# A change to a kernel

A Trainium2 kernel in Tile for eight cores. Each change is traced through the code before it is run; then its result is given, and at the end why.

## The inputs

From the reference program:

~~~python
D_MODEL = 1024
BATCH = 1
SEQ = 256
DEPTH = 2
GRID_W = 64
NA_HEADS = 16
NA_HEAD_DIM = D_MODEL // NA_HEADS
WIN_H = 8
WIN_W = 16
GQA_Q_HEADS = 16
GQA_KV_HEADS = 4
GQA_HEAD_DIM = D_MODEL // GQA_Q_HEADS
ROPE_THETA = 10000.0
Q_BLOCK = 128
D_FF = D_MODEL * 7 // 2
N_EXPERTS = 8
TOP_K = 2
EPS = 1e-6
N_EVEN = (DEPTH + 1) // 2
N_ODD = DEPTH // 2
kernel_name = "hybrid_natten_axial_gqa_moe_encoder"
_drawn_inputs = setup_float32
def setup_float32(seed: int = 0) -> dict:
    key = jax.random.key(0)
    ks = jax.random.split(key, 16)
    f32 = jnp.float32
    D = D_MODEL
    nq = GQA_Q_HEADS * GQA_HEAD_DIM
    nkv = GQA_KV_HEADS * GQA_HEAD_DIM
    def w(k, shape, fan_in):
        return jax.random.normal(k, shape, f32) * (fan_in ** -0.5)
    return {
        "x": jax.random.normal(ks[0], (BATCH, SEQ, D), f32),
        "norm_g": 1.0 + 0.05 * jax.random.normal(ks[1], (DEPTH, 4, D), f32),
        "na_w_qkv": w(ks[2], (N_EVEN, D, 3 * NA_HEADS * NA_HEAD_DIM), D),
        "na_rpb": 0.02 * jax.random.normal(ks[3], (N_EVEN, NA_HEADS, 2 * WIN_H - 1, 2 * WIN_W - 1), f32),
        "na_w_o": w(ks[4], (N_EVEN, NA_HEADS * NA_HEAD_DIM, D), NA_HEADS * NA_HEAD_DIM),
        "gqa_w_qkv": w(ks[5], (N_ODD, D, nq + 2 * nkv), D),
        "gqa_q_norm": 1.0 + 0.05 * jax.random.normal(ks[6], (N_ODD, GQA_HEAD_DIM), f32),
        "gqa_k_norm": 1.0 + 0.05 * jax.random.normal(ks[7], (N_ODD, GQA_HEAD_DIM), f32),
        "gqa_w_o": w(ks[8], (N_ODD, nq, D), nq),
        "ffn_w_gate": w(ks[9], (N_EVEN, D, D_FF), D),
        "ffn_w_up": w(ks[10], (N_EVEN, D, D_FF), D),
        "ffn_w_down": w(ks[11], (N_EVEN, D_FF, D), D_FF),
        "moe_w_router": w(ks[12], (N_ODD, D, N_EXPERTS), D),
        "moe_w_gate": w(ks[13], (N_ODD, N_EXPERTS, D, D_FF), D),
        "moe_w_up": w(ks[14], (N_ODD, N_EXPERTS, D, D_FF), D),
        "moe_w_down": w(ks[15], (N_ODD, N_EXPERTS, D_FF, D), D_FF),
    }
def setup_float32(seed=0):
    import zlib
    import numpy as np
    out = dict(_drawn_inputs(seed))
    spreads = {}
    factors = {}
    for name, (base, spread) in spreads.items():
        noise = np.random.default_rng([zlib.crc32(name.encode()), seed]).standard_normal(out[name].shape)
        drawn = base * np.exp(spread * noise) if base else spread * noise
        out[name] = __import__('jax').numpy.asarray(drawn.astype(out[name].dtype))
    for name, factor in factors.items():
        out[name] = (out[name] * factor).astype(out[name].dtype)
    return out
def setup_inputs():
    return {k: jnp.asarray(v).astype(jnp.bfloat16) for k, v in setup_float32(0).items()}
~~~

## The kernel

This version passes the check below. Lines that stand in the diff are not repeated here, as marked.

~~~python
import numpy as np
import concourse.bass as bass
from concourse import mybir
F32 = mybir.dt.float32
F16 = mybir.dt.float16
BF16 = mybir.dt.bfloat16
U32 = mybir.dt.uint32
ALU = mybir.AluOpType
ACTF = mybir.ActivationFunctionType
AX = mybir.AxisListType
EPS = 1e-6
HS = 0.125
CAP = 256
ALL = ("core_a", "core_b", "hbm")
# ... lines 15 to 22 stand in the diff
        "moe_w_gate": (None, ALL, None, None),
        "moe_w_up": (None, ALL, None, None),
        "moe_w_down": (None, ALL, None, None),
# ... lines 26 to 34 stand in the diff
    c = p % 64
    cs = np.clip(c - 8, 0, 48)
    j = np.arange(64)
    ok = (j[None] >= cs[:, None]) & (j[None] < cs[:, None] + 16)
    flip = (p // 64) * 64 + 63 - p % 64
    mask = np.where(ok, 3e38, -1e30).astype(np.float32)[flip]
    half = np.arange(16, dtype=np.float32) / 16.0
    freqs = (10000.0 ** (-half)).astype(np.float32)
# ... lines 43 to 49 stand in the diff
            cos[:, uu, o:o + 16] = np.cos(ang)
            cos[:, uu, o + 16:o + 32] = np.cos(ang)
            sin[:, uu, o:o + 16] = -np.sin(ang)
            sin[:, uu, o + 16:o + 32] = np.sin(ang)
    f32c = np.concatenate([same, ident, cos.reshape(128, 128), sin.reshape(128, 128),
                           np.broadcast_to(np.arange(8, dtype=np.float32), (128, 8))], 1)
    lowc = np.concatenate([ident, tri, ones, iotam], 1)
    return f32c, lowc, mask
def kernel(tc, ins, outs):
    nc = tc.nc
    out = outs[0]
    f32c, lowc, maskc = _consts()
    f32_d = nc.inline_tensor(f32c.astype(np.float32), name="cf32")
# ... lines 63 to 71 stand in the diff
        big = es.enter_context(tc.sbuf_pool(name="big", bufs=14))
        work = es.enter_context(tc.sbuf_pool(name="work", bufs=1))
        psum = es.enter_context(tc.psum_pool(name="ps", bufs=8))
        def K(shape, dt, name):
            return keep.tile(shape, dt, name=name)
        def W(shape, dt, name, tag=None):
            return work.tile(shape, dt, name=name, tag=tag or name)
        def L(shape, dt, name):
# ... lines 80 to 98 stand in the diff
        cosc = cf[:, 256:384].rearrange("p (u d) -> p u d", u=2)
# ... lines 100 to 188 stand in the diff
            return f"{s}{cnt[0]}"
        def rstd_of(src, eps=EPS):
            junk = W([128, 256], BF16, "junk")
            ss = W([128, 1], F32, nm("ss"))
            nc.scalar.activation(junk[:], src, ACTF.Square, accum_out=ss[:])
            ps = PS([128, 1], F32, nm("pss"))
            nc.tensor.matmul(ps[:], lhsT=same, rhs=ss[:], start=True, stop=True)
            ms = W([128, 1], F32, nm("ms"))
            nc.vector.tensor_scalar(ms[:], ps[:], eps, None, ALU.add)
            rs = W([128, 1], F32, nm("rs"))
            nc.gpsimd.tensor_tensor(rs[:], ms[:], nhalf[:], ALU.pow)
            return rs
        def normed(h, rs, gi, dt, name):
            f = W([128, 256], dt, name)
            nc.vector.scalar_tensor_tensor(f[:], h, rs[:], gb[:, gi, :], ALU.mult, ALU.mult)
            return f
        def transposed(f, ident, dt, name):
            ps = PS([128, 2, 128], dt, nm("pt"))
# ... lines 207 to 249 stand in the diff
            hn = W([128, 256], dt, hname)
# ... lines 251 to 335 stand in the diff
            moe_w(mg, i, "moe_w_gate", "mg")
            moe_w(mu, i, "moe_w_up", "mu")
        for i in range(7):
            moe_d(i)
        hid = W([128, 4, 256], F16, "hid", "t2a")
        for fc in range(4):
            gp = PS([128, 256], F32, nm("gp"))
# ... lines 343 to 368 stand in the diff
        nc.scalar.copy(v1[:], qp[:, :, 192:256])
        sm = W([128, 6], F32, "sm")
        nc.vector.tensor_reduce(sm[:], sq[:].rearrange("p u (h d) -> p (u h) d", d=64), AX.X, ALU.add)
        sme = W([128, 6], F32, "sme")
        nc.vector.tensor_scalar(sme[:], sm[:], 1.0 / 64.0, EPS, ALU.mult, ALU.add)
        rq = W([128, 6], F32, "rq")
        nc.gpsimd.tensor_tensor(rq[:], sme[:], nhalf[:].to_broadcast([128, 6]), ALU.pow)
        A = W([128, 2, 192], F32, "ropeA", "r0")
        B = W([128, 2, 192], F32, "ropeB", "r1")
        nc.vector.tensor_tensor(A[:], qp[:, :, 0:192], Tc[:].rearrange("p u h d -> p u (h d)"), ALU.mult)
        for f_ in range(2):
            for u in range(2):
                bvw = B[:, u].rearrange("p (q f e) -> p q f e", f=2, e=16)
                qvw = qp[:, u, 0:192].rearrange("p (q f e) -> p q f e", f=2, e=16)
                tvw = Ts[:, u].rearrange("p h d -> p (h d)").rearrange("p (q f e) -> p q f e", f=2, e=16)
                nc.vector.tensor_tensor(bvw[:, :, f_], qvw[:, :, 1 - f_], tvw[:, :, f_], ALU.mult)
        nc.vector.tensor_tensor(A[:], A[:], B[:], ALU.add)
        qkr = W([128, 2, 256], F16, "qkr")
        Av = A[:].rearrange("p u (h d) -> p u h d", d=64)
        rv = rq[:].rearrange("p (u h) -> p u h", u=2)
        for u in range(2):
            nc.vector.tensor_tensor(qkr[:, u, 0:192].rearrange("p (h d) -> p h d", d=64), Av[:, u], rv[:, u].unsqueeze(2).to_broadcast([128, 3, 64]), ALU.mult)
            nc.vector.tensor_copy(qkr[:, u, 192:256], qkr[:, u, 128:192])
        tq = PS([128, 2, 2, 128], F16, "tq")
        for u in range(2):
            for s in range(2):
                nc.tensor.transpose(tq[:, s, u], qkr[:, u, s * 128:(s + 1) * 128], id16)
# ... lines 396 to 437 stand in the diff
        pos = W([128, 2], F32, "pos")
        nc.vector.scalar_tensor_tensor(pos[:], sel[:], -1024.0, pp[:], ALU.mult, ALU.add)
        def expert(base, C):
            oh = W([128, 2, C], F16, "oh", "P0")
            for u in range(2):
                nc.vector.tensor_scalar(oh[:, u], iotam[:, base:base + C], pos[:, u:u + 1], None, ALU.is_equal)
            fg = W([128, 8, C], F16, "fg")
            for hf in range(4):
                gps = PS([128, 2, C], F32, nm("gps"))
# ... lines 447 to 453 stand in the diff
                nc.vector.tensor_scalar(ohg[:, u], iotam[:, base:base + C], pos[:, u:u + 1], gcol[:, u:u + 1], ALU.is_equal, ALU.mult)
            hidm = W([128, 28, C], F16, "hidm")
            Y = [[PS([128, 512], F32, nm("Y")) for _ in range(2)] for _ in range(2)]
            def down(gi):
                for f4 in range(4):
                    fc = gi * 4 + f4
                    for m in range(2):
                        for n in range(2):
                            nc.tensor.matmul(Y[m][n][:], lhsT=hidm[:, fc, m * 128:(m + 1) * 128], rhs=md[gi][:, f4, n * 512:(n + 1) * 512], start=(fc == 0), stop=(fc == 27))
            for gi in range(7):
                for q in range(2):
                    gp = PS([128, 2, C], F32, nm("mgp"))
                    up = PS([128, 2, C], F32, nm("mup"))
                    for ps, w in ((gp, mg[gi]), (up, mu[gi])):
# ... lines 468 to 474 stand in the diff
                if gi:
                    down(gi - 1)
            down(6)
            ys = W([128, 2, 1024], F16, "ys")
            sc = W([128, 2, 256], F16, "sc")
            for m in range(2):
# ... lines 481 to 487 stand in the diff
            for u in range(2):
                for n in range(2):
# ... lines 490 to 499 stand in the diff
~~~

## The check

Each version is built for the chip and then run in the instruction-level simulator with its race detector on. The run must end, and the outputs must be finite and agree with the reference within bounds. A version can fail by a data race, a semaphore race, a deadlock, NaN or inf, wrong values, a read of memory that it has not written, or a refusal by the build. The simulator fills memory that was never written with NaN and refuses most reads of bytes that still belong to an earlier tile. Tile gives a tile its slot at its first write; tiles of one tag take their slots in the order in which the code first writes them, while other ready work may be reordered; a deadlock over slots is found when the kernel is built.

## Change 1, to the kernel above

~~~diff
--- before.py
+++ after.py
@@ -15,8 +15,6 @@
 def input_shard_spec():
     return {
         "na_rpb": (None, ALL, None, None),
-        "na_w_o": (None, ALL, None),
-        "gqa_w_o": (None, ALL, None),
         "ffn_w_gate": (None, None, ALL),
         "ffn_w_up": (None, None, ALL),
         "ffn_w_down": (None, ALL, None),
@@ -26,9 +24,8 @@
     }
 def _consts():
     p = np.arange(128)
-    u, b, t = p // 64, (p // 16) % 4, p % 16
     ident = np.eye(128, dtype=np.float32)
-    same = ((u[:, None] == u[None]) & (t[:, None] == t[None])).astype(np.float32) / 1024.0
+    same = (p[:, None] % 32 == p[None] % 32).astype(np.float32) / 1024.0
     tri = (p[:, None] < p[None]).astype(np.float32)
     ones = np.ones((128, 128), np.float32)
     iotam = np.broadcast_to(np.arange(256, dtype=np.float32) - 1024.0, (128, 256))
@@ -43,7 +40,8 @@
     cos = np.zeros((128, 2, 64), np.float32)
     sin = np.zeros((128, 2, 64), np.float32)
     for uu in range(2):
-        tok = uu * 128 + p
+        m = uu * 128 + p
+        tok = ((m // 16) % 2) * 128 + (m // 32) * 16 + m % 16
         for blk, pos in ((0, tok // 64), (1, tok % 64)):
             ang = pos[:, None].astype(np.float32) * freqs[None]
             o = blk * 32
@@ -63,9 +61,10 @@
     low_d = nc.inline_tensor(lowc.astype(np.float16), name="cf16")
     import ml_dtypes
     esel = np.zeros((128, 128), np.float32)
-    esel[:4] = (np.arange(4)[:, None] == ((np.arange(128) // 16) % 4)[None])
+    esel[:4] = (np.arange(4)[:, None] == (np.arange(128) // 32)[None])
     bfc = np.concatenate([np.eye(128, dtype=np.float32)[(np.arange(128) // 64) * 64 + 63 - np.arange(128) % 64], maskc, esel], 1).astype(ml_dtypes.bfloat16)
     bf_d = nc.inline_tensor(bfc, name="cbf16")
+    eye_d = nc.inline_tensor(np.broadcast_to(np.arange(8, dtype=np.float32), (128, 8)).copy(), name="ceye")
     from contextlib import ExitStack
     with ExitStack() as es:
         keep = es.enter_context(tc.sbuf_pool(name="keep", bufs=1))
@@ -80,19 +79,29 @@
             return big.tile(shape, dt, name=name, tag="L")
         def PS(shape, dt, name):
             return psum.tile(shape, dt, name=name, tag="b")
+        rA = L([128, 2, 8, 256], F16, "rA")
+        rB = L([128, 2, 8, 256], F16, "rB")
+        R1, R3, R5, R7 = rA[:, 0], rA[:, 1], rB[:, 0], rB[:, 1]
+        rO1 = K([128, 8, 32], F16, "rO1")
+        rO2 = K([128, 8, 32], F16, "rO2")
+        rY1 = K([128, 8, 256], F16, "rY1")
+        rY2 = K([128, 8, 256], F16, "rY2")
+        rF = K([128, 2048], F16, "rF")
+        rZ = K([128, 2048], BF16, "rZ")
+        cc = es.enter_context(tc.collective(
+            replica_groups=[list(range(8))],
+            shared_outs=[t[:] for t in (rA, rB, rO1, rO2, rY1, rY2, rZ)], sems=10))
+        nhalf = K([128, 1], F32, "nhalf")
+        nc.gpsimd.memset(nhalf[:], -0.5)
         pid = nc.sync.partition_id()
-        r12 = L([128, 2, 8, 256], F16, "r12")
-        r34 = L([128, 2, 8, 256], F16, "r34")
-        r56 = L([128, 2, 8, 256], F16, "r56")
-        r7 = K([128, 2048], F16, "r7")
-        r8 = K([128, 2], F32, "r8")
-        r9 = K([128, 8, 256], F16, "r9")
-        r10 = K([128, 2048], BF16, "r10")
+        pidA = nc.scalar.partition_id()
         xs = K([128, 256], BF16, "xs")
-        for u in range(2):
-            nc.sync.dma_start(
-                out=xs[u * 64:(u + 1) * 64, :],
-                in_=ins["x"][0, bass.ds(pid * 16 + u * 128, 16), :].rearrange("t (b c) -> b t c", c=256))
+        x3 = ins["x"][0].rearrange("(u s) c -> u s c", u=2)
+        for b in range(4):
+            q, pv = (nc.sync, pid) if b % 2 == 0 else (nc.scalar, pidA)
+            q.dma_start(
+                out=xs[b * 32:(b + 1) * 32, :],
+                in_=x3[:, bass.ds(pv * 16, 16), b * 256:(b + 1) * 256])
         cf = K([128, 520], F32, "cf")
         nc.scalar.dma_start(out=cf[:], in_=f32_d[:, :])
         same, idf = cf[:, 0:128], cf[:, 128:256]
@@ -100,89 +109,91 @@
         sinc = cf[:, 384:512].rearrange("p (u d) -> p u d", u=2)
         iota8 = cf[:, 512:520]
         gb = K([128, 8, 256], BF16, "gb")
-        def load_g(lo, n):
-            for u in range(2):
-                nc.scalar.dma_start(
-                    out=gb[u * 64:(u + 1) * 64, lo, :],
-                    in_=bass.AP(ins["norm_g"], lo * 1024, [[256, 4], [0, 16], [1, 256]]))
-        load_g(0, 1)
+        nc.scalar.dma_start(out=gb[:, 0, :], in_=bass.AP(ins["norm_g"], 0, [[256, 4], [0, 32], [1, 256]]))
         cl = K([128, 640], F16, "cl")
-        nc.scalar.dma_start(out=cl[:], in_=low_d[:, :])
+        nc.sync.dma_start(out=cl[:], in_=low_d[:, :])
         id16, tri, ones, iotam = cl[:, 0:128], cl[:, 128:256], cl[:, 256:384], cl[:, 384:640]
+        cb = K([128, 320], BF16, "cb")
+        nc.sync.dma_start(out=cb[:], in_=bf_d[:, :])
+        idb, maskt = cb[:, 0:128], cb[:, 128:192]
+        def wload(dst, src, nh):
+            n = dst.shape[1] // nh
+            for hh in range(nh):
+                nc.sync.dma_start(out=dst[:, hh * n:(hh + 1) * n], in_=src[:, hh * n:(hh + 1) * n])
         naw = L([128, 8, 384], BF16, "naw")
         for s in range(3):
             nc.sync.dma_start(
                 out=naw[:, :, s * 128:(s + 1) * 128],
                 in_=ins["na_w_qkv"][0, :, bass.ds(pid * 128 + s * 1024, 128)].rearrange("(k p) n -> p k n", p=128))
-        cb = K([128, 320], BF16, "cb")
-        nc.scalar.dma_start(out=cb[:], in_=bf_d[:, :])
-        idb, maskt = cb[:, 0:128], cb[:, 128:192]
-        bias = K([128, 2, 2, 4, 64], BF16, "bias")
-        for u in range(2):
-            for r2 in range(2):
-                for h in range(2):
-                    r = 2 * u + r2
-                    nc.scalar.dma_start(
-                        out=bias[r2 * 64:(r2 + 1) * 64, h, u],
-                        in_=bass.AP(ins["na_rpb"], h * 465 + (7 - r) * 31 - 48, [[1, 64], [31, 4], [1, 64]]))
-        nawo = K([128, 1024], BF16, "nawo")
-        nc.sync.dma_start(out=nawo[:], in_=ins["na_w_o"][0])
+        bias = K([128, 2, 6, 64], BF16, "bias")
+        for r2 in range(2):
+            for h in range(2):
+                nc.sync.dma_start(
+                    out=bias[r2 * 64:(r2 + 1) * 64, h],
+                    in_=bass.AP(ins["na_rpb"], h * 465 + (5 - r2) * 31 - 48, [[1, 64], [31, 6], [1, 64]]))
         g4 = W([4, 7, 256], BF16, "g4", "yp")
-        nc.scalar.dma_start(out=g4[:], in_=bass.AP(ins["norm_g"], 1024, [[256, 4], [1024, 7], [1, 256]]))
+        nc.sync.dma_start(out=g4[:], in_=bass.AP(ins["norm_g"], 1024, [[256, 4], [1024, 7], [1, 256]]))
+        def load_wo(src, name):
+            t = [L([128, 4, 1024], BF16, f"{name}{i}") for i in range(2)]
+            v = ins[src][0].rearrange("(k p) n -> p k n", p=128)
+            for i in range(2):
+                wload(t[i], v[:, i * 4:(i + 1) * 4], 2)
+            return t
+        nawo = load_wo("na_w_o", "nawo")
+        qkg = K([128, 2, 64], BF16, "qkg")
+        nc.sync.dma_start(out=qkg[:, 0], in_=bass.AP(ins["gqa_q_norm"], 0, [[0, 128], [1, 64]]))
+        nc.sync.dma_start(out=qkg[:, 1], in_=bass.AP(ins["gqa_k_norm"], 0, [[0, 128], [1, 64]]))
+        wrb = K([128, 8, 8], BF16, "wrb")
+        nc.sync.dma_start(out=wrb[:], in_=ins["moe_w_router"][0].rearrange("(k p) n -> p k n", p=128))
+        mye = K([128, 1], F32, "mye")
+        nc.sync.dma_start(out=mye[:], in_=eye_d[:, bass.ds(pid, 1)])
         wg = L([128, 8, 448], BF16, "wg")
-        nc.sync.dma_start(out=wg[:], in_=ins["ffn_w_gate"][0].rearrange("(k p) n -> p k n", p=128))
+        wload(wg, ins["ffn_w_gate"][0].rearrange("(k p) n -> p k n", p=128), 2)
         wu = L([128, 8, 448], BF16, "wu")
-        nc.sync.dma_start(out=wu[:], in_=ins["ffn_w_up"][0].rearrange("(k p) n -> p k n", p=128))
+        wload(wu, ins["ffn_w_up"][0].rearrange("(k p) n -> p k n", p=128), 2)
         wd = L([128, 4, 1024], BF16, "wd")
-        nc.sync.dma_start(out=wd[:112], in_=ins["ffn_w_down"][0].rearrange("(k p) n -> p k n", p=112))
-        gqw = K([128, 8, 256], BF16, "gqw")
+        wload(wd[:112], ins["ffn_w_down"][0].rearrange("(k p) n -> p k n", p=112), 2)
+        gqw = L([128, 8, 256], BF16, "gqw")
         kv = pid // 2
         for lo, n, off in ((0, 128, pid * 128), (128, 64, kv * 64 + 1024), (192, 64, kv * 64 + 1280)):
             nc.sync.dma_start(
                 out=gqw[:, :, lo:lo + n],
                 in_=ins["gqa_w_qkv"][0, :, bass.ds(off, n)].rearrange("(k p) n -> p k n", p=128))
-        gqwo = K([128, 1024], BF16, "gqwo")
-        nc.sync.dma_start(out=gqwo[:], in_=ins["gqa_w_o"][0])
-        wrb = K([128, 8, 8], BF16, "wrb")
-        nc.scalar.dma_start(out=wrb[:], in_=ins["moe_w_router"][0].rearrange("(k p) n -> p k n", p=128))
-        qkg = K([128, 2, 64], BF16, "qkg")
-        nc.scalar.dma_start(out=qkg[:, 0], in_=bass.AP(ins["gqa_q_norm"], 0, [[0, 128], [1, 64]]))
-        nc.scalar.dma_start(out=qkg[:, 1], in_=bass.AP(ins["gqa_k_norm"], 0, [[0, 128], [1, 64]]))
+        gqwo = load_wo("gqa_w_o", "gqwo")
         mg, mu, md = [None] * 7, [None] * 7, [None] * 7
         def moe_w(lst, i, src, nm):
             lst[i] = L([128, 8, 512], BF16, f"{nm}{i}")
             v = ins[src][0, 0].rearrange("(k p) n -> p k n", p=128)
-            for hh in range(2):
-                nc.sync.dma_start(out=lst[i][:, hh * 4:(hh + 1) * 4], in_=v[:, hh * 4:(hh + 1) * 4, i * 512:(i + 1) * 512])
+            wload(lst[i], v[:, :, i * 512:(i + 1) * 512], 2)
         def moe_d(i):
             md[i] = L([128, 4, 1024], BF16, f"md{i}")
             v = ins["moe_w_down"][0, 0].rearrange("(k p) n -> p k n", p=128)
-            for hh in range(2):
-                nc.sync.dma_start(out=md[i][:, hh * 2:(hh + 1) * 2], in_=v[:, i * 4 + hh * 2:i * 4 + hh * 2 + 2, :])
-        nhalf = K([128, 1], F32, "nhalf")
-        nc.gpsimd.memset(nhalf[:], -0.5)
-        bv = bias[:].rearrange("p u h i j -> p (u h i) j")
-        nc.vector.tensor_tensor(bv, bv, maskt.unsqueeze(1).to_broadcast([128, 16, 64]), ALU.min)
-        for q in range(4):
-            ps = PS([128, 448], F32, f"gbp{q}")
-            nc.tensor.matmul(ps[:], lhsT=cb[0:4, 192:320], rhs=g4[:].rearrange("p g c -> p (g c)")[:, q * 448:(q + 1) * 448], start=True, stop=True)
-            nc.any.tensor_copy(gb[:, 1:8].rearrange("p g c -> p (g c)")[:, q * 448:(q + 1) * 448], ps[:])
-        wr = K([128, 8, 8], F32, "wr")
-        nc.gpsimd.tensor_copy(wr[:], wrb[:])
+            wload(md[i], v[:, i * 4:(i + 1) * 4], 2)
+        wr = K([128, 8, 8], F16, "wr")
         Tc = K([128, 2, 3, 64], F32, "Tc")
         Ts = K([128, 2, 3, 64], F32, "Ts")
         qk32 = K([128, 2, 64], F32, "qk32")
-        nc.gpsimd.tensor_scalar(qk32[:, 0], qkg[:, 0], 0.125, None, ALU.mult)
-        nc.gpsimd.tensor_copy(qk32[:, 1], qkg[:, 1])
-        for hd in range(3):
-            gsrc = qk32[:, 0 if hd < 2 else 1]
-            gv = gsrc.rearrange("p (r f e) -> p r f e", r=2, f=2)
-            for u in range(2):
-                nc.gpsimd.tensor_tensor(Tc[:, u, hd], cosc[:, u], gsrc, ALU.mult)
-                sv = sinc[:, u].rearrange("p (r f e) -> p r f e", r=2, f=2)
-                tv = Ts[:, u, hd].rearrange("p (r f e) -> p r f e", r=2, f=2)
-                for f in range(2):
-                    nc.gpsimd.tensor_tensor(tv[:, :, f], sv[:, :, f], gv[:, :, 1 - f], ALU.mult)
+        def setup_bias():
+            bv = bias[:].rearrange("p h i j -> p (h i) j")
+            nc.vector.tensor_tensor(bv, bv, maskt.unsqueeze(1).to_broadcast([128, 12, 64]), ALU.min)
+        def setup_gains():
+            for q in range(4):
+                ps = PS([128, 448], F32, f"gbp{q}")
+                nc.tensor.matmul(ps[:], lhsT=cb[0:4, 192:320], rhs=g4[:].rearrange("p g c -> p (g c)")[:, q * 448:(q + 1) * 448], start=True, stop=True)
+                evac(gb[:, 1:8].rearrange("p g c -> p (g c)")[:, q * 448:(q + 1) * 448], ps[:], q)
+        def setup_rope():
+            nc.gpsimd.tensor_copy(wr[:], wrb[:])
+            nc.gpsimd.tensor_scalar(qk32[:, 0], qkg[:, 0], 0.125, None, ALU.mult)
+            nc.gpsimd.tensor_copy(qk32[:, 1], qkg[:, 1])
+            for hd in range(3):
+                gsrc = qk32[:, 0 if hd < 2 else 1]
+                gv = gsrc.rearrange("p (r f e) -> p r f e", r=2, f=2)
+                for u in range(2):
+                    nc.gpsimd.tensor_tensor(Tc[:, u, hd], cosc[:, u], gsrc, ALU.mult)
+                    sv = sinc[:, u].rearrange("p (r f e) -> p r f e", r=2, f=2)
+                    tv = Ts[:, u, hd].rearrange("p (r f e) -> p r f e", r=2, f=2)
+                    for f in range(2):
+                        nc.gpsimd.tensor_tensor(tv[:, :, f], sv[:, :, f], gv[:, :, 1 - f], ALU.mult)
         cnt = [0]
         def nm(s):
             cnt[0] += 1
@@ -207,43 +218,29 @@
             for j in range(2):
                 nc.tensor.transpose(ps[:, j], f[:, j * 128:(j + 1) * 128], ident)
             o = W([128, 2, 128], dt, name)
-            for j in range(2):
-                dst = o[:, j].rearrange("p (b u t) -> p u b t", u=2, b=4)
-                src = ps[:, j].rearrange("p (u b t) -> p u b t", u=2, b=4)
-                if j == 0:
-                    nc.vector.tensor_copy(dst, src)
-                else:
-                    nc.scalar.copy(dst, src)
+            nc.vector.tensor_copy(o[:], ps[:])
             return o
         def send(i, dst, src, **kw):
             inc = cc.remote_dma_broadcast_einops(dst, src, remote_sem=cc.sems[i], **kw)
             cc.wait_inc(cc.sems[i], inc, acquire=[dst])
         def ag_T(i, dst, fT):
-            send(i, dst, fT[:].rearrange("p j n -> p (j n)"), repeat="R p f -> S p R f")
+            send(i, dst.rearrange("p k n -> p (k n)"), fT[:].rearrange("p j n -> p (j n)"), repeat="R p (k n) -> S p (k R n)", sizes=dict(k=8))
         def a2a(i, dst, yp):
             send(i, dst, yp[:], rearrange="R (S t) (v c) -> S (v t) R c", sizes=dict(t=16, v=8))
+        def a2a_heads(i, dst, OT):
+            send(i, dst, OT[:], rearrange="R p (S n) -> S p R n", sizes=dict(n=32))
         def ag_rows(i, dst, f):
             send(i, dst, f[:], repeat="R (v t) c -> S (R t) (v c)", sizes=dict(t=16))
-        def rhs_tok(rv, kc):
-            b, j = kc // 2, kc % 2
-            v = rv.rearrange("p r (j b u t) -> p j b u r t", j=2, u=2, b=4)
-            return v[:, j, b]
-        def natural(rv, name):
-            x = W([128, 8, 256], F16, "xnat", "t4")
-            for kc in range(8):
-                o = x[:, kc].rearrange("p (u r t) -> p u r t", u=2, t=16)
-                if kc % 2 == 0:
-                    nc.vector.tensor_copy(o, rhs_tok(rv, kc))
-                else:
-                    nc.scalar.copy(o, rhs_tok(rv, kc))
-            return x
+        def tok_nat(v):
+            return v.rearrange("p (r u t) -> p u r t", u=2, t=16)
+        def KB(k):
+            return (k % 4) * 2 + k // 4
         def summed(rv):
             ps = PS([128, 256], F32, nm("sum"))
             for r in range(8):
                 nc.tensor.matmul(ps[:], lhsT=id16, rhs=rv[:, r], start=(r == 0), stop=(r == 7))
             return ps
-        def post(rv, h, gi, hname, eps=EPS, dt=F32):
-            ps = summed(rv)
+        def post(ps, h, gi, hname, eps=EPS, dt=F32):
             rs = rstd_of(ps[:], eps)
             t = W([128, 256], F32, "postt")
             nc.vector.scalar_tensor_tensor(t[:], ps[:], rs[:], gb[:, gi, :], ALU.mult, ALU.mult)
@@ -251,85 +248,82 @@
             nc.vector.tensor_tensor(hn[:], h, t[:], ALU.add)
             return hn
         def attention(qT, kT, vf, biased):
-            PT = W([128, 2, 2, 2, 128], F16, "PT", "t2a")
-            sps = [PS([128, 2, 256], F32, nm("sp")) for _ in range(2)]
+            sps = [[PS([128, 256], F32, nm("sp")) for _ in range(2)] for _ in range(2)]
             if biased:
-                for h in range(2):
-                    nc.tensor.matmul(sps[h][:].rearrange("p u k -> p (u k)"), lhsT=idb, rhs=bias[:, h].rearrange("p u i j -> p (u i j)"), start=True, stop=False)
+                for u in range(2):
+                    for h in range(2):
+                        nc.tensor.matmul(sps[u][h][:], lhsT=idb, rhs=bias[:, h, 2 - 2 * u:6 - 2 * u].rearrange("p i j -> p (i j)"), start=True, stop=False)
             for u in range(2):
                 for h in range(2):
                     hs = slice(h * 64, h * 64 + 64)
-                    nc.tensor.matmul(sps[h][:, u], lhsT=qT[hs, u * 128:(u + 1) * 128], rhs=kT[hs, :], start=not biased, stop=(u == 1 or not biased))
-            for h in range(2):
-                sp = sps[h]
-                nmx = W([128, 2], F32, nm("nmx"))
-                nc.vector.tensor_reduce(nmx[:], sp[:], AX.X, ALU.max, negate=True)
-                P = W([128, 2, 256], F16, f"P{h}")
-                l = W([128, 2], F32, nm("l"))
-                for u in range(2):
-                    nc.scalar.activation(P[:, u], sp[:, u], ACTF.Exp, bias=nmx[:, u:u + 1], accum_out=l[:, u:u + 1])
-                rl = W([128, 2], F32, nm("rl"))
-                nc.vector.reciprocal(rl[:], l[:])
-                for u in range(2):
-                    nc.vector.tensor_scalar(P[:, u], P[:, u], rl[:, u:u + 1], None, ALU.mult)
-                tp = PS([128, 2, 2, 128], F16, nm("tp"))
-                for u in range(2):
+                    nc.tensor.matmul(sps[u][h][:], lhsT=qT[hs, u * 128:(u + 1) * 128], rhs=kT[hs, :], start=not biased, stop=True)
+            OT = W([128, 256], F16, "OT")
+            for u in range(2):
+                op = PS([128, 128], F32, nm("op"))
+                for h in range(2):
+                    sp = sps[u][h]
+                    nmx = W([128, 1], F32, nm("nmx"))
+                    nc.vector.tensor_reduce(nmx[:], sp[:], AX.X, ALU.max, negate=True)
+                    P = W([128, 256], F16, f"P{u}{h}")
+                    l = W([128, 1], F32, nm("l"))
+                    if biased:
+                        nc.scalar.activation(tok_nat(P[:]), sp[:].rearrange("p (u r t) -> p u r t", u=2, t=16), ACTF.Exp, bias=nmx[:], accum_out=l[:])
+                    else:
+                        nc.scalar.activation(P[:], sp[:], ACTF.Exp, bias=nmx[:], accum_out=l[:])
+                    rl = W([128, 1], F32, nm("rl"))
+                    nc.vector.reciprocal(rl[:], l[:])
+                    nc.vector.tensor_scalar(P[:], P[:], rl[:], None, ALU.mult)
+                    tp = PS([128, 2, 128], F16, nm("tp"))
                     for kc in range(2):
-                        nc.tensor.transpose(tp[:, kc, u], P[:, u, kc * 128:(kc + 1) * 128], id16)
-                if h == 0:
-                    nc.vector.tensor_copy(PT[:, h], tp[:])
+                        nc.tensor.transpose(tp[:, kc], P[:, kc * 128:(kc + 1) * 128], id16)
+                    PT = W([128, 2, 128], F16, f"PT{u}{h}")
+                    evac(PT[:], tp[:], h)
+                    for kc in range(2):
+                        nc.tensor.matmul(op[h * 64:h * 64 + 64, :], lhsT=vf(kc, h), rhs=PT[:, kc], start=(kc == 0), stop=(kc == 1))
+                if biased:
+                    evac(tok_nat(OT[:])[:, u], op[:].rearrange("p (s t) -> p s t", t=16), u)
                 else:
-                    nc.scalar.copy(PT[:, h], tp[:])
-            op = PS([128, 256], F32, nm("op"))
-            for h in range(2):
-                for kc in range(2):
-                    nc.tensor.matmul(op[h * 64:h * 64 + 64, :], lhsT=vf(kc, h), rhs=PT[:, h, kc].rearrange("p u q -> p (u q)"), start=(kc == 0), stop=(kc == 1))
-            OT = W([128, 256], F16, "OT")
-            nc.vector.tensor_copy(OT[:], op[:])
+                    evac(OT[:, u * 128:(u + 1) * 128], op[:], u)
             return OT
+        def ypv(yp, u, n):
+            return yp[:].rearrange("p (b u c) -> p u b c", u=2, b=4)[:, u, 2 * n:2 * n + 2]
         def evac(dst, src, k):
             if k % 2 == 0:
                 nc.vector.tensor_copy(dst, src)
             else:
                 nc.scalar.copy(dst, src)
-        def oproj(OT, wo, name):
-            yp = W([128, 2048], F16, "yp")
-            for u in range(2):
-                for n in range(2):
-                    ps = PS([128, 512], F32, nm("opj"))
-                    nc.tensor.matmul(ps[:], lhsT=OT[:, u * 128:(u + 1) * 128], rhs=wo[:, n * 512:(n + 1) * 512], start=True, stop=True)
-                    evac(yp[:, u * 1024 + n * 512:u * 1024 + (n + 1) * 512], ps[:], u * 2 + n)
-            return yp
-        R1, R2 = r12[:, 0], r12[:, 1]
-        R3, R4 = r34[:, 0], r34[:, 1]
-        R5, R6 = r56[:, 0], r56[:, 1]
-        cc = es.enter_context(tc.collective(
-            replica_groups=[list(range(8))],
-            shared_outs=[r12[:], r34[:], r56[:], r7[:], r8[:], r9[:], r10[:]], sems=10))
+        def oproj(rO, wo):
+            ps = PS([128, 256], F32, nm("opj"))
+            for r in range(8):
+                for b in range(4):
+                    nc.tensor.matmul(ps[b * 32:(b + 1) * 32, :], lhsT=rO[:, r], rhs=wo[r // 4][:, r % 4, b * 256:(b + 1) * 256], start=(r == 0), stop=(r == 7))
+            return ps
+        setup_bias()
         rs = rstd_of(xs[:])
         f = normed(xs[:], rs, 0, F16, "f")
         ag_T(0, R1, transposed(f, id16, F16, "fT"))
+        setup_gains()
+        setup_rope()
         qk = []
         for s in range(2):
             ps = PS([128, 256], F32, nm("qk"))
             for kc in range(8):
-                nc.tensor.matmul(ps[:], lhsT=naw[:, kc, s * 128:(s + 1) * 128], rhs=rhs_tok(R1, kc), start=(kc == 0), stop=(kc == 7))
+                nc.tensor.matmul(ps[:], lhsT=naw[:, KB(kc), s * 128:(s + 1) * 128], rhs=tok_nat(R1[:, kc]), start=(kc == 0), stop=(kc == 7))
             o = W([128, 256], F16, f"qkT{s}")
             if s == 0:
                 nc.scalar.mul(o[:], ps[:], 0.125)
             else:
                 nc.vector.tensor_copy(o[:], ps[:])
             qk.append(o)
-        x0 = natural(R1, "x0")
         vps = PS([128, 2, 128], F32, "vps")
         for u in range(2):
             for kc in range(8):
-                nc.tensor.matmul(vps[:, u], lhsT=x0[:, kc, u * 128:(u + 1) * 128], rhs=naw[:, kc, 256:384], start=(kc == 0), stop=(kc == 7))
+                nc.tensor.matmul(vps[:, u], lhsT=R1[:, kc, u * 128:(u + 1) * 128], rhs=naw[:, KB(kc), 256:384], start=(kc == 0), stop=(kc == 7))
         v0 = W([128, 2, 128], F16, "v0")
         nc.vector.tensor_copy(v0[:], vps[:])
         OT = attention(qk[0], qk[1], lambda kc, h: v0[:, kc, h * 64:(h + 1) * 64], True)
-        a2a(1, R2, oproj(OT, nawo, "yp"))
-        h1 = post(R2, xs[:], 1, "h1")
+        a2a_heads(1, rO1[:], OT)
+        h1 = post(oproj(rO1, nawo), xs[:], 1, "h1")
         f = normed(h1[:], rstd_of(h1[:]), 2, F16, "f")
         ag_T(2, R3, transposed(f, id16, F16, "fT"))
         for i in range(7):
@@ -343,26 +337,26 @@
             up = PS([128, 256], F32, nm("up"))
             for ps, w in ((gp, wg), (up, wu)):
                 for kc in range(8):
-                    nc.tensor.matmul(ps[:112], lhsT=w[:, kc, fc * 112:(fc + 1) * 112], rhs=rhs_tok(R3, kc), start=(kc == 0), stop=(kc == 7))
+                    nc.tensor.matmul(ps[:112], lhsT=w[:, KB(kc), fc * 112:(fc + 1) * 112], rhs=R3[:, kc], start=(kc == 0), stop=(kc == 7))
             sg = W([128, 256], F32, f"sg{fc % 2}")
             nc.scalar.activation(sg[:112], gp[:112], ACTF.Silu)
-            nc.vector.scalar_tensor_tensor(hid[:112, fc], sg[:112], HS, up[:112], ALU.mult, ALU.mult)
+            nc.vector.scalar_tensor_tensor(
+                hid[:112, fc].rearrange("p (u r t) -> p u r t", u=2, t=16), tok_nat(sg[:112]), HS, tok_nat(up[:112]), ALU.mult, ALU.mult)
         yp = W([128, 2048], F16, "yp")
         for u in range(2):
             for n in range(2):
                 ps = PS([128, 512], F32, nm("dn"))
                 for fc in range(4):
                     nc.tensor.matmul(ps[:], lhsT=hid[:112, fc, u * 128:(u + 1) * 128], rhs=wd[:112, fc, n * 512:(n + 1) * 512], start=(fc == 0), stop=(fc == 3))
-                evac(yp[:, u * 1024 + n * 512:u * 1024 + (n + 1) * 512], ps[:], u * 2 + n)
-        a2a(3, R4, yp)
-        h2 = post(R4, h1[:], 3, "h2", EPS * HS * HS)
+                evac(ypv(yp, u, n), ps[:].rearrange("p (b c) -> p b c", b=2), u * 2 + n)
+        a2a(3, rY1[:], yp)
+        h2 = post(summed(rY1), h1[:], 3, "h2", EPS * HS * HS)
         f = normed(h2[:], rstd_of(h2[:]), 4, F16, "f")
         ag_T(4, R5, transposed(f, id16, F16, "fT"))
-        x1 = natural(R5, "x1")
         qp = PS([128, 2, 256], F32, "qp")
         for u in range(2):
             for kc in range(8):
-                nc.tensor.matmul(qp[:, u], lhsT=x1[:, kc, u * 128:(u + 1) * 128], rhs=gqw[:, kc, :], start=(kc == 0), stop=(kc == 7))
+                nc.tensor.matmul(qp[:, u], lhsT=R5[:, kc, u * 128:(u + 1) * 128], rhs=gqw[:, KB(kc), :], start=(kc == 0), stop=(kc == 7))
         sq = W([128, 2, 192], F32, "sq", "t2b")
         nc.scalar.activation(sq[:], qp[:, :, 0:192], ACTF.Square)
         v1 = W([128, 2, 64], F16, "v1")
@@ -396,42 +390,45 @@
         qkT = W([128, 2, 256], F16, "qkT")
         nc.vector.tensor_copy(qkT[:], tq[:].rearrange("p s u q -> p s (u q)"))
         OT = attention(qkT[:, 0], qkT[:, 1], lambda kc, h: v1[:, kc, :], False)
-        a2a(5, R6, oproj(OT, gqwo, "yp"))
-        h3 = post(R6, h2[:], 5, "h3")
+        a2a_heads(5, rO2[:], OT)
+        h3 = post(oproj(rO2, gqwo), h2[:], 5, "h3")
         rs = rstd_of(h3[:])
         f = normed(h3[:], rs, 6, F16, "f")
-        ag_rows(6, r7[:], f)
-        ff = normed(h3[:], rs, 6, F32, "ff")
-        ffT = transposed(ff, idf, F32, "ffT")
-        lg = PS([32, 8], F32, "lg")
-        fv = ffT[:].rearrange("p j (b n) -> p j b n", b=4)
-        for kc in range(8):
-            b, j = kc // 2, kc % 2
-            nc.tensor.matmul(lg[:], lhsT=fv[:, j, b], rhs=wr[:, kc, :], start=(kc == 0), stop=(kc == 7))
-        lgs = W([32, 8], F32, "lgs")
+        ag_T(6, R7, transposed(f, id16, F16, "fT"))
+        lg = PS([128, 2, 8], F32, "lg")
+        for u in range(2):
+            for kc in range(8):
+                nc.tensor.matmul(lg[:, u], lhsT=R7[:, kc, u * 128:(u + 1) * 128], rhs=wr[:, KB(kc), :], start=(kc == 0), stop=(kc == 7))
+        lgs = W([128, 2, 8], F32, "lgs")
         nc.vector.tensor_copy(lgs[:], lg[:])
-        m8 = W([32, 8], F32, "m8")
-        i8 = W([32, 8], U32, "i8")
-        nc.vector.max(m8[:], lgs[:])
-        nc.vector.max_index(i8[:], m8[:], lgs[:])
-        i8f = W([32, 2], F32, "i8f")
-        nc.vector.tensor_copy(i8f[:], i8[:, 0:2])
-        df = W([32, 1], F32, "df")
-        nc.vector.tensor_tensor(df[:], m8[:, 1:2], m8[:, 0:1], ALU.subtract)
-        th = W([32, 1], F32, "th")
+        m8 = W([128, 2, 8], F32, "m8")
+        i8 = W([128, 2, 8], U32, "i8")
+        for u in range(2):
+            nc.vector.max(m8[:, u], lgs[:, u])
+            nc.vector.max_index(i8[:, u], m8[:, u], lgs[:, u])
+        for q in range(4):
+            tf = PS([128, 2, 2, 128], F16, nm("tf"))
+            for k2 in range(2):
+                for g in range(2):
+                    nc.tensor.transpose(tf[:, k2, g], R7[:, q * 2 + k2, g * 128:(g + 1) * 128], id16)
+            nc.scalar.copy(rF[:, q * 512:(q + 1) * 512], tf[:].rearrange("p k g c -> p (k g c)"))
+        df = W([128, 2], F32, "df")
+        nc.vector.tensor_tensor(df[:], m8[:, :, 1], m8[:, :, 0], ALU.subtract)
+        th = W([128, 2], F32, "th")
         nc.scalar.activation(th[:], df[:], ACTF.Tanh, scale=0.5)
-        gt = W([32, 2], F32, "gt")
-        nc.vector.tensor_scalar(gt[:, 0:1], th[:], -0.5, 0.5, ALU.mult, ALU.add)
-        nc.vector.tensor_scalar(gt[:, 1:2], th[:], 0.5, 0.5, ALU.mult, ALU.add)
-        ga = W([32, 8], F32, "ga")
-        gb2 = W([32, 8], F32, "gb2")
-        nc.vector.tensor_scalar(ga[:], iota8[:32], i8f[:, 0:1], gt[:, 0:1], ALU.is_equal, ALU.mult)
-        nc.vector.tensor_scalar(gb2[:], iota8[:32], i8f[:, 1:2], gt[:, 1:2], ALU.is_equal, ALU.mult)
-        nc.vector.tensor_tensor(ga[:], ga[:], gb2[:], ALU.add)
-        send(7, r8[:], ga[:], rearrange="R (u t) S -> S (R t) u", sizes=dict(t=16))
-        gcol = r8
+        i8f = W([128, 2, 2], F32, "i8f")
+        nc.vector.tensor_copy(i8f[:], i8[:, :, 0:2])
+        gt = W([128, 2, 2], F32, "gt")
+        nc.vector.tensor_scalar(gt[:, :, 0], th[:], -0.5, 0.5, ALU.mult, ALU.add)
+        nc.vector.tensor_scalar(gt[:, :, 1], th[:], 0.5, 0.5, ALU.mult, ALU.add)
+        hit = W([128, 2, 2], F32, "hit")
+        nc.vector.tensor_scalar(hit[:], i8f[:], mye[:], None, ALU.is_equal)
+        gsel = W([128, 2, 2], F32, "gsel")
+        nc.vector.tensor_tensor(gsel[:], hit[:], gt[:], ALU.mult)
+        gcol = W([128, 2], F32, "gcol")
+        nc.vector.tensor_tensor(gcol[:], gsel[:, :, 0], gsel[:, :, 1], ALU.add)
         sel = W([128, 2], F16, "sel")
-        nc.vector.tensor_scalar(sel[:], gcol[:], 0.0, None, ALU.is_gt)
+        nc.vector.tensor_tensor(sel[:], hit[:, :, 0], hit[:, :, 1], ALU.add)
         pp = PS([128, 2], F32, "pp")
         nc.tensor.matmul(pp[:], lhsT=tri, rhs=sel[:], start=True, stop=False)
         nc.tensor.matmul(pp[:, 1:2], lhsT=ones, rhs=sel[:, 0:1], start=False, stop=True)
@@ -447,7 +444,7 @@
                 for k in range(2):
                     kc = hf * 2 + k
                     for u in range(2):
-                        nc.tensor.matmul(gps[:, k], lhsT=r7[:, u * 1024 + kc * 128:u * 1024 + (kc + 1) * 128], rhs=oh[:, u], start=(u == 0), stop=(u == 1))
+                        nc.tensor.matmul(gps[:, k], lhsT=rF[:, kc * 256 + u * 128:kc * 256 + u * 128 + 128], rhs=oh[:, u], start=(u == 0), stop=(u == 1))
                 evac(fg[:, hf * 2:(hf + 1) * 2], gps[:], hf)
             ohg = W([128, 2, C], F16, "ohg")
             for u in range(2):
@@ -468,7 +465,7 @@
                         for f2 in range(2):
                             f4 = q * 2 + f2
                             for kc in range(8):
-                                nc.tensor.matmul(ps[:, f2], lhsT=w[:, kc, f4 * 128:(f4 + 1) * 128], rhs=fg[:, kc], start=(kc == 0), stop=(kc == 7))
+                                nc.tensor.matmul(ps[:, f2], lhsT=w[:, KB(kc), f4 * 128:(f4 + 1) * 128], rhs=fg[:, kc], start=(kc == 0), stop=(kc == 7))
                     sg = W([128, 2, C], F32, f"msg{q}", f"r{q}")
                     nc.scalar.activation(sg[:], gp[:], ACTF.Silu)
                     nc.vector.scalar_tensor_tensor(hidm[:, gi * 4 + q * 2:gi * 4 + q * 2 + 2], sg[:], HS, up[:], ALU.mult, ALU.mult)
@@ -481,7 +478,7 @@
                 tg = PS([128, 2, 128], F16, nm("tg"))
                 for u in range(2):
                     nc.tensor.transpose(tg[:, u], ohg[:, u, m * 128:(m + 1) * 128], id16)
-                nc.vector.tensor_copy(sc[:, m], tg[:].rearrange("p u q -> p (u q)"))
+                nc.vector.tensor_copy(sc[:, m].rearrange("p (u r t) -> p u r t", u=2, t=16), tok_nat(tg[:].rearrange("p u q -> p (u q)")))
                 for n in range(2):
                     evac(ys[:, m, n * 512:(n + 1) * 512], Y[m][n][:], n)
             yp = W([128, 2048], F16, "yp")
@@ -490,10 +487,13 @@
                     ps = PS([128, 512], F32, nm("scp"))
                     for m in range(2):
                         nc.tensor.matmul(ps[:], lhsT=sc[:, m, u * 128:(u + 1) * 128], rhs=ys[:, m, n * 512:(n + 1) * 512], start=(m == 0), stop=(m == 1))
-                    evac(yp[:, u * 1024 + n * 512:u * 1024 + (n + 1) * 512], ps[:], u * 2 + n)
+                    evac(ypv(yp, u, n), ps[:].rearrange("p (b c) -> p b c", b=2), u * 2 + n)
             return yp
         yp = expert(0, CAP)
-        a2a(8, r9[:], yp)
-        h4 = post(r9[:], h3[:], 7, "h4", EPS * HS * HS, BF16)
-        ag_rows(9, r10[:], h4)
-        nc.sync.dma_start(out=out[0].rearrange("(u p) c -> p u c", p=128), in_=r10[:].rearrange("p (u c) -> p u c", u=2))
+        a2a(8, rY2[:], yp)
+        h4 = post(summed(rY2), h3[:], 7, "h4", EPS * HS * HS, BF16)
+        ag_rows(9, rZ[:], h4)
+        o3 = out[0].rearrange("(u p) (b c) -> u p b c", p=128, b=4)
+        z3 = rZ[:].rearrange("p (b u c) -> u p b c", u=2, b=4)
+        nc.sync.dma_start(out=o3[0], in_=z3[0])
+        nc.scalar.dma_start(out=o3[1], in_=z3[1])
~~~

### Trace

1. Inventory, in diff order.
- Shard spec: `na_w_o` and `gqa_w_o` become whole.
- Constants: `same`, `cos/sin`, `esel` follow partition order (b u t) and token order m=(r u t); `eye_d` is new.
- Buffers: `rA`, `rB` in tag L; `rO1`, `rO2`, `rY1`, `rY2`, `rF`, `rZ` in `keep`; `tc.collective` moves up.
- Loads: `xs` in four, `gb` row 0, `cl`/`cb` on sync, a six-row `bias`, `wload`, `load_wo`, `gqw` into L, `mye`.
- Setup becomes functions; `wr` is F16.
- `ag_T` layout, `a2a_heads`, `tok_nat`, `KB`; `natural` goes.
- Attention uses a bank per (u,h); `oproj` contracts all heads after the exchange.
- Router runs on every core for all tokens; send 7 goes; `rF` is made by transposes.
- `sc`, `yp` and output views are reordered.

2. Input layout. `xs[b*32:(b+1)*32]` receives `x3[:, ds(pv*16,16), b*256:...]`: 2·16·256 elements into 32·256. Partition is b·32+u·16+t. `same` tests p%32, hence sums the four b parts of one token. `gb` row 0 repeats each 256 chunk 32 times, and `esel` uses p//32. Each DMA uses its own queue's `pid` or `pidA`. Consistent.

3. Does `ag_T` place features where the weights expect them? `fT` has free index j·128+b·32+u·16+t, split by k=8 into k=j·4+b, n=u·16+t. Destination is `p (k R n)`, thus R1[:,k,R·32+n]. The feature block is 2b+j. `KB(0)=0`, `KB(5)=(1)*2+1=3` (j=1, b=1), `KB(7)=7`. Every contraction over R1, R3, R5, R7 uses `KB`, and the expert's gate/up does too because `rF` keeps k order. Agreed.

4. First attention. Q and K use `tok_nat(R1[:, kc])`, giving natural order; V uses R1 directly, m order. The Exp writes `tok_nat(P[:])` from `(u r t)` scores, so probabilities get m order on the key axis and match `v0`. Queries are natural; `tok_nat(OT[:])[:, u]` takes `(s t)` with s=8 and puts them in m order. Bias: element i'+2-2u has row offset 5-r2+2-2u+i' = 7-(2u+r2)+i', equal to the old 7-r+i. The lowest address is 4·31-48=76; the highest is 465+155-48+155+126=853, below 930. In bounds and equal.

5. Score banks: four tiles of [128,256] F32, each with a bias matmul `start=True` over the whole tile, then one `stop=True` matmul. The two row tiles h=0,1 land in different tiles, so different banks. `tp` and `op` make at most six live in one u trip. The eight slots suffice; a next `op` is written only after its own `tp`, and earlier ones are evacuated without needing later tiles.

6. Head exchange: OT[p, S·32+n] becomes rO[p,R,n] on core S. Global input row of `wo` is R·128+p, and `wo[r // 4][:, r % 4]` is that row block. Output goes to partitions b·32..b·32+31, column block b: the xs layout.

7. Could four open groups in one bank destroy each other? `start=(r == 0)` is issued for b=0..3 at partitions 0, 32, 64, 96 with M=32. The Trainium skill's PSUM page states that first_mm clears bits per bank × 32-partition quadrant, and that groups in different quadrants of a bank are independent. At r=0,b=1 only quadrant 1 is cleared. Its TensorE page lists 0/32/64/96 as legal output starts, and all four use the same full row range. Closed on values; a stricter builder rule about partition 96 cannot be seen.

8. FFN. gp/up columns are in m order; `hid` is written through `(u r t)` from `tok_nat(sg)`, `tok_nat(up)`, thus natural. Three free dimensions per operand, one PSUM input. `ypv` puts column half n at b=2n,2n+1; `a2a` v=b·2+u yields partition b·32+u·16+t. Correct for FFN and experts.

9. RoPE: m=uu·128+p gives tok=((m//16)%2)·128+(m//32)·16+m%16. For m=50: u=1, r=1, t=2, tok=146=128+16+2. Correct. Attention two remains wholly in m order.

10. Router: lg has two sequential groups, done before the next start. `max`/`max_index` get eight elements. `mye` holds pid, loaded through `eye_d[:, bass.ds(pid, 1)]`. `hit` selects slots; `gcol` and `sel` follow; `gt` weights are 0.5∓0.5·tanh. Does F16 routing flip experts? All cores read the same R7 bits, so choices agree between cores; F16 rounding of f adds about 1e-4 to logits, and h3 already carries F16 errors. A flip is possible but unlikely.

11. `rF` column q·512+k2·256+g·128 equals kc·256+u·128 in the gather. All 2048 columns are written. `sc` turns m order natural. `z3`, `o3` share (u, p, b, c), and `rZ` row R·16+t, column v·256+c is right.

12. Slots in tag L: rA, rB, naw, nawo×2, wg, wu, wd, gqw, gqwo×2 is 11 of 14, each at most 8192 bytes. mg0, mu0, mg1 take the rest; mu1 follows naw's release. All fourteen slots are free for these tiles before the experts, holding mg0..mu6; md0 follows mg0, whose reads precede `down(0)` in PE order. Nothing printed on sync behind these loads is needed sooner than the output, so no cycle.

13. Space: `keep` drops about 3.6 KB (22792 bytes removed, 19076 added); work loses `xnat` and `ff`/`ffT`, gaining roughly 3 KB of P/PT tiles. Net shrinkage.

14. Reuse and sends: R1/R3 and R5/R7 occupy disjoint halves; each send has its own semaphore and acquire, and 7 is merely unused. R halves are written once. `gcol` replaces `r8` with a local tile, so the removed wait has no reader. `evac` and `nm` exist before the setup calls. How `remote_dma_broadcast_einops` parses `(k R n)` is left out.

15. Weighing: no definite fault. The riskiest new access is `ps[b * 32:(b + 1) * 32, :]` with four open groups, closed by quadrant-wise clearing; next come unseen builder limits on partition 96 and the einops pattern. The forecast is a pass, with a refusal by the build as the main alternative.

Verdict before the run: it passes the check (chance of passing: 73 in 100).

### Result

The version was refused by the build.

~~~text
AssertionError: scalar_tensor_tensor: in0 lowers to [[256, 112], [16, 2], [32, 8], [1, 16]], which has 3 free dimensions of more than one element; the compiler back end takes at most two besides the partition dimension (contiguous dimensions merge: slice or rearrange the operand so that they do, or issue one scalar_tensor_tensor per outer index) (the compiler back end: "ScalarTensorTensor instruction requires 2D or 3D inputs")
~~~

## Trying a fix

The message refuses the FFN's `scalar_tensor_tensor`. Its in0, `tok_nat(sg[:112])`, splits 256 columns as r=8, u=2, t=16 and orders them u, r, t: steps 16, 32, 1 and counts 2, 8, 16, on 112 partitions of row step 256. No neighbouring pair merges, so three free dimensions remain where two are allowed. `tok_nat(up[:112])` has the same form. Change 1 set this off: the old operands were plain `sg[:112]` and `up[:112]`. Step 8 counted the three dimensions and accepted them. The repair must keep the reorder with two free dimensions per operand, so each u gets its own instruction over (r, t). The expert's `sg[:]` and `up[:]` merge, and `normed`, `postt` and `pos` are flat. The remaining `tok_nat` uses are copies, an activation and matmul operands, not this instruction.

~~~diff
--- before.py
+++ after.py
@@ -341,6 +341,7 @@
             sg = W([128, 256], F32, f"sg{fc % 2}")
             nc.scalar.activation(sg[:112], gp[:112], ACTF.Silu)
-            nc.vector.scalar_tensor_tensor(
-                hid[:112, fc].rearrange("p (u r t) -> p u r t", u=2, t=16), tok_nat(sg[:112]), HS, tok_nat(up[:112]), ALU.mult, ALU.mult)
+            for u in range(2):
+                nc.vector.scalar_tensor_tensor(
+                    hid[:112, fc, u * 128:(u + 1) * 128].rearrange("p (r t) -> p r t", t=16), tok_nat(sg[:112])[:, u], HS, tok_nat(up[:112])[:, u], ALU.mult, ALU.mult)
         yp = W([128, 2048], F16, "yp")
         for u in range(2):
~~~

Each operand now has at most dimensions 8 and 16: steps 32, 1 on the inputs, contiguous on `hid`. The two u halves cover all 256 columns in natural order, on the same tiles, so neither slots nor space change. The refusal came during the build, so later faults may have been hidden: the three-dimensional Exp output, matmul outputs starting at partition 96, the einops pattern with `(k R n)`, and F16 routing. The old kernel's three-dimensional copies make the first less likely. A pass is favoured. Chance of passing: 71 in 100.

The patched version passed the check.

The run confirms that the check accepts the line in this form; the patched version was not run on a chip. The patch cures the fault for the check: each u half is a separate instruction and the values are the same. It gives up the single instruction per `fc`: four become eight. The reorder could also go into the FFN matmuls' `rhs`, where the Q and K lines use `tok_nat(R1[:, kc])`.

## Why change 1 failed

The rule that decides the case is stated by the message: the compiler back end takes at most two free dimensions of more than one element in a `scalar_tensor_tensor` operand, after contiguous dimensions merge. Before the change, `sg[:112]` and `up[:112]` were contiguous in the free direction, and the reordering of tokens was done earlier, by `rhs_tok(R3, kc)` on the matmul's `rhs`.

On a chip. The build refuses this version, so no program exists and nothing reaches a chip.

The trace in hindsight. Step 8 went wrong. It reached the line, counted "Three free dimensions per operand, one PSUM input", and closed with "Correct for FFN and experts". It tested where elements land and took it for granted that three free dimensions are legal for this instruction. The count was also wrong for the output: `hid[:112, fc]` split as (u r t) keeps its order, so it merges back into one free dimension, and only the two `tok_nat` inputs have three. The permutation itself was traced rightly.

The printed code gave the shape of both inputs and showed that the earlier operands were plain. Three-dimensional `tok_nat` patterns on activations, copies and matmul operands do not license them here: the patched version keeps them on the Exp, on the `sc` copy and on `rhs=tok_nat(R1[:, kc])`.

Step 15's "no definite fault" rested on step 8 and was false. It kept a refusal as the main alternative, but for partition 96 and the einops pattern, neither of which was the cause; the patched version keeps both and passes.

To carry over. When a change gives a `scalar_tensor_tensor` a rearranged or sliced operand, write out each operand's steps, merge contiguous dimensions, and check that at most two free dimensions of more than one element remain. A pattern accepted on a copy, activation or matmul operand does not show that this instruction accepts it.
